# A change to a kernel

A Trainium2 kernel in raw Bass. Each change is traced through the code before it is run; then its result is given, and at the end why.

## The inputs

From the reference program:

~~~python
D_MODEL = 1024
BATCH = 1
SEQ = 512
DEPTH = 1
DEC_BATCH = 8
DEC_SEQ = 16
PAST_LEN = 256
CHUNK = 64
Q_BLOCK = 128
ROPE_THETA = 10000.0
EPS = 1e-6
RET_HEADS = 4
RET_DK = D_MODEL // RET_HEADS
RET_DV = 2 * RET_DK
RET_W_QK = RET_HEADS * RET_DK
RET_W_V = RET_HEADS * RET_DV
DIFF_HEADS = 8
DIFF_DH = D_MODEL // (2 * DIFF_HEADS)
DIFF_DV = 2 * DIFF_DH
DIFF_W_QK = DIFF_HEADS * 2 * DIFF_DH
DIFF_W_V = DIFF_HEADS * DIFF_DV
N_BRANCHES = 2
IN_COLS = 2 * RET_W_QK + 2 * RET_W_V + 2 * DIFF_W_QK + DIFF_W_V + N_BRANCHES * D_MODEL
N_GROUPS = 4
EXPERTS_PER_GROUP = 4
N_EXPERTS = N_GROUPS * EXPERTS_PER_GROUP
TOP_K = 2
D_EXPERT = 512
kernel_name = 'hybrid_retention_diffattn_hmoe_stream_step'
~~~

The reference program's inputs, by name, type and shape:

~~~text
x_prompt: float32 [1, 512, 1024]
x_sample: float32 [8, 16, 1024]
c_prompt: float32 [1, 1024]
c_sample: float32 [8, 1024]
cache_diff_k: float32 [1, 8, 256, 8, 128]
cache_diff_v: float32 [1, 8, 256, 8, 128]
state_ret: float32 [1, 8, 4, 256, 512]
w_ada: float32 [1, 1024, 6144]
b_ada: float32 [1, 6144]
norm1_g: float32 [1, 1024]
w_in: float32 [1, 1024, 11264]
diff_qnorm_g: float32 [1, 64]
diff_knorm_g: float32 [1, 64]
diff_lambda_q1: float32 [1, 64]
diff_lambda_k1: float32 [1, 64]
diff_lambda_q2: float32 [1, 64]
diff_lambda_k2: float32 [1, 64]
diff_subln_g: float32 [1, 128]
w_br_ret: float32 [1, 2048, 1024]
w_br_diff: float32 [1, 1024, 1024]
w_out: float32 [1, 1024, 1024]
norm2_g: float32 [1, 1024]
w_group: float32 [1, 1024, 4]
b_group: float32 [1, 4]
w_expert_router: float32 [1, 1024, 16]
b_expert: float32 [1, 16]
w1: float32 [1, 16, 1024, 512]
w3: float32 [1, 16, 1024, 512]
w2: float32 [1, 16, 512, 1024]
~~~

## The kernel

This version passes the check below. Parts that the changes do not touch are left out, as marked.

~~~python
import math
from contextlib import ExitStack
from typing import NamedTuple
import numpy as np
import concourse.bass as bass
from concourse import mybir
F32 = mybir.dt.float32
F32R = mybir.dt.float32r
I32 = mybir.dt.int32
BF16 = mybir.dt.bfloat16
ALU = mybir.AluOpType
ACT = mybir.ActivationFunctionType
AX = mybir.AxisListType.X
P = 128
D_MODEL = 1024
SEQ = 512
DEC_B = 8
DEC_L = 16
PAST = 256
CHUNK = 64
EPS = 1e-6
NT = (SEQ + DEC_B * DEC_L) // P
NP_T = SEQ // P
KT = D_MODEL // P
RH, RDK, RDV = 4, 256, 512
DH, DDH, DDV = 8, 64, 128
# ... lines 27 to 33 left out
W = 512
# ... lines 35 to 39 left out
        self.nc, self.at, self.end = nc, start, end
    def __call__(self, name, shape, dt, at=None):
# ... lines 42 to 48 left out
class Links:
    def __init__(self, eng, sem, base=0):
        self.eng, self.sem, self.base, self.n = eng, sem, base, 0
    def __call__(self, ins):
        self.n += 1
        ins.then_inc(self.sem, 1)
# ... lines 55 to 92 left out
        self.piece, self.release, self.turn, self.done, self.job = {}, {}, {}, {}, {}
# ... lines 94 to 96 left out
        before = [0] * NT
# ... lines 98 to 105 left out
def retention_order():
# ... lines 107 to 109 left out
    def unit():
        u = next(ada)
        return [("AD", u)], [("SP", u)]
# ... lines 113 to 138 left out
def phase_r(nc, io, K):
# ... lines 140 to 146 left out
    with ExitStack() as ctx:
        sem = lambda name: K.semaphore("r_" + name)
        many = lambda name, n: [sem(f"{name}{i}") for i in range(n)]
        raw, lo, hi = K.ring
        S = nc.alloc_sbuf_tensor_at("r_S", [P, 8, RDV], F32, offset=K.wts_at + 32768)
# ... lines 152 to 161 left out
        tmp = sb("r_tmp", [P, 2, W], F32, at=at_scT)
# ... lines 163 to 180 left out
        st = sb("r_st", [P, 5, 8], F32)
# ... lines 182 to 190 left out
        pj = K.pj
        sm = [ctx.enter_context(nc.psum_tensor(f"r_sm{i}", [P, W], F32)) for i in range(2)]
        X = ctx.enter_context(nc.psum_tensor("r_X", [P, W], F32))
# ... lines 194 to 206 left out
        roped, kd_done, z_done, qz_set = map(sem, ("qk_roped", "kd_done", "z_done", "qz_set"))
# ... lines 208 to 226 left out
        def job_done(eng, *job):
            eng.wait_ge(sm_done, o.job[job] + 1)
        def job_taken(eng, *job):
            eng.wait_ge(sm_free[o.job[job] % 2], o.job[job] // 2 + 1)
# ... lines 231 to 234 left out
        def bank_done(eng, name, t):
            eng.wait_ge(pj_done, o.done[name, t])
        def bank_taken(eng, name, t):
            eng.wait_ge(pj_free[t], o.turn[name, t] + 1)
# ... lines 239 to 245 left out
        def _(sp):
# ... lines 247 to 251 left out
            def load_piece(name, p):
                n, h = o.piece[name, p], int(name[-1])
                if n >= 4:
                    sp.wait_ge(*uses[weights[n // 4 - 1], p])
                if name[:2] == "QK":
                    for c, col in enumerate((COL_RQ, COL_RK)):
                        src = w_in[p * 256:(p + 1) * 256, col + h * RDK:col + (h + 1) * RDK].rearrange("(k r) n -> r k n", k=2)
                        sp.dma_start(raw[:, p, :, c * RDK:(c + 1) * RDK], src).then_inc(loaded[p], 16)
                elif name[:2] == "BR":
                    sp.dma_start(raw[:, p], halves_of(io["w_br_ret"][0], h * RDV)[p]).then_inc(loaded[p], 16)
                else:
                    c0 = {"V": COL_RV + h * RDV, "G": COL_RG + h * RDV, "GR": COL_GATE + h * W, "DQ": COL_DQ, "DK": COL_DK}[name[:-1]]
                    sp.dma_start(raw[:, p], rows_of(w_in, c0)[p]).then_inc(loaded[p], 16)
# ... lines 265 to 279 left out
            def load_S(h, q):
# ... lines 281 to 283 left out
                for j in range(4):
                    d, b = stream(4 * q + j)
                    sp.dma_start(S[:, q % 2 * 4 + j], io["state_ret"][0, b, h, d * P:(d + 1) * P, :]).then_inc(S_in[q % 2], 16)
            def store_S(h, q):
                for j in (2, 3):
                    job_taken(sp, "U", h, 4 * q + j)
                for j in range(4):
                    d, b = stream(4 * q + j)
                    sp.dma_start(io["o_state_s"][0, b, h, d * P:(d + 1) * P, :], S[:, q % 2 * 4 + j]).then_inc(S_out[q % 2], 16)
# ... lines 293 to 415 left out
        def _(act):
# ... lines 417 to 423 left out
            for t in range(NT):
# ... lines 425 to 427 left out
                act.activation(sq[:], x[:, t], ACT.Square, accum_out=st[:, 0, t:t + 1]).then_inc(sumsq_x, 1)
            act.wait_ge(var_x, 1)
            act.activation(st[:, 2, 0:NT], st[:, 1, 0:NT], ACT.Sqrt).then_inc(std_x, 1)
            act.wait_ge(rstd_x, 1)
            for t in range(3):
                act.activation(x[:, t], x[:, t], ACT.Copy, scale=st[:, 3, t:t + 1]).then_inc(xn_done, 1)
            def take_xT(q):
                act.wait_ge(xT_done, q + 1)
                act.activation(xT[quarter(q)], pj[q % 4][:].rearrange("p (k c) -> p k c", c=P), ACT.Copy).then_inc(xT_a, 1)
# ... lines 437 to 447 left out
            def take(name, dst, func, done=None):
                for t in range(NT):
                    bank_done(act, name, t)
                    act.activation(dst(t), pj[t][:], func).then_inc(pj_free[t], 1)
# ... lines 452 to 455 left out
            def squares(h, t):
# ... lines 457 to 463 left out
                act.activation(S_sq[:], bank[:], ACT.Square, accum_out=st[:, 0, t:t + 1]).then_inc(sumsq, 1)
            def take_state(h, d):
# ... lines 466 to 468 left out
                act.activation(S_p[:, d], job_bank("S", h, d)[:], ACT.Copy).then_inc(job_free("S", h, d), 1)
# ... lines 470 to 489 left out
            for h in range(RH + 1):
                first = f"QK{h}" if h < RH else "GR0"
                if h:
# ... lines 493 to 499 left out
                    act.activation(st[:, 2, 0:NT], st[:, 1, 0:NT], ACT.Sqrt).then_inc(std_done, 1)
# ... lines 501 to 550 left out
        def _(dve):
# ... lines 552 to 554 left out
            dve.tensor_scalar(st[:, 1, 0:NT], st[:, 0, 0:NT], 1.0 / D_MODEL, EPS, ALU.mult, ALU.add).then_inc(var_x, 1)
# ... lines 556 to 558 left out
            for t in (3, 4):
                dve.tensor_scalar(x[:, t], x[:, t], st[:, 3, t:t + 1], None, ALU.mult).then_inc(xT_d, 1)
            for q in range(1, 2 * NT, 2):
                dve.wait_ge(xT_done, q + 1)
                dve.tensor_copy(xT[quarter(q)], pj[q % 4][:].rearrange("p (k c) -> p k c", c=P)).then_inc(xT_d, 1)
            def modulate(half):
# ... lines 565 to 580 left out
                for k in range(4 * half, 4 * half + 4):
                    tail = xT[:, k, SEQ:].rearrange("p (b l) -> p b l", l=DEC_L)
                    part = mid[:, k].rearrange("p (b l) -> p b l", l=DEC_L)
# ... lines 584 to 586 left out
                    dve.tensor_tensor(tail, part, both(shf, k), ALU.add).then_inc(h_done, 1)
# ... lines 588 to 592 left out
            def rotate(h, t):
                bank_taken(dve, f"QK{h}", t)
                a = qk[:, t].rearrange("p a (e c) -> p (a e) c", e=2)
                cos = bc(rope[:, t, 0].unsqueeze(1), [P, 4, P])
                sin = bc(rope[:, t, 1].unsqueeze(1), [P, 4, P])
                t1 = tmp[:, 0].rearrange("p (a e c) -> p a e c", a=2, e=2)
                t2 = tmp[:, 1].rearrange("p (a e c) -> p a e c", a=2, e=2)
                ae = qk[:, t].rearrange("p a (e c) -> p a e c", e=2)
                n = h * NT + ROPE_ORDER.index(t)
                if n:
                    dve.wait_ge(roped, n)
                links(dve.tensor_tensor(tmp[:, 0].rearrange("p (a c) -> p a c", a=4), a, cos, ALU.mult))
                links(dve.tensor_tensor(tmp[:, 1].rearrange("p (a c) -> p a c", a=4), a, sin, ALU.mult))
                links.sync()
                dve.tensor_tensor(ae[:, :, 0], t1[:, :, 0], t2[:, :, 1], ALU.subtract)
                dve.tensor_tensor(ae[:, :, 1], t1[:, :, 1], t2[:, :, 0], ALU.add).then_inc(roped, 1)
# ... lines 609 to 618 left out
            def update(h, u):
                job_done(dve, "U", h, u)
                dve.scalar_tensor_tensor(S[:, u % 8], S[:, u % 8], K.g16[:, h:h + 1], job_bank("U", h, u)[:], ALU.mult, ALU.add) \
                   .then_inc(job_free("U", h, u), 1)
            def gated_o(h, t):
                dve.wait_ge(sumsq, h * NT + t + 1)
                if t < NP_T:
                    bank_taken(dve, f"G{h}", t)
                    dve.tensor_tensor(gate[:, t], pj[t][:], gate[:, t], ALU.mult).then_inc(pj_free[t], 1)
# ... lines 628 to 634 left out
            def take_spread(u):
# ... lines 636 to 639 left out
                if unit_cols(u).start // D_MODEL == 4:
                    ins = dve.scalar_tensor_tensor(dst, src, 1.0, g2[0:9, u % 2], ALU.add, ALU.mult)
                else:
                    ins = dve.tensor_copy(dst, src)
                ins.then_inc(job_free("SP", u), 1)
            def add_branch(h, j, t):
                bank_done(dve, f"BR{h}" + "ab"[j], t)
                a = K.acc_ret[:, t, j * W:(j + 1) * W]
                if h == 0:
                    ins = dve.tensor_scalar(a, pj[t][:], st[:, 3, t:t + 1], None, ALU.mult)
                else:
                    ins = dve.scalar_tensor_tensor(a, pj[t][:], st[:, 3, t:t + 1], a, ALU.mult, ALU.add)
                ins.then_inc(pj_free[t], 1)
            dve.wait_ge(rope_in, 32)
            u = 0
            for h in range(RH + 1):
                if h:
# ... lines 657 to 664 left out
                    dve.tensor_scalar(st[:, 1, 0:NT], st[:, 0, 0:NT], 1.0 / RDV, EPS, ALU.mult, ALU.add).then_inc(var_done, 1)
# ... lines 666 to 724 left out
        def _(pe):
# ... lines 726 to 765 left out
            def small(*job):
                n = o.job[job]
                if n >= 2:
                    pe.wait_ge(sm_free[n % 2], n // 2)
                return sm[n % 2]
# ... lines 771 to 795 left out
            def unit(u):
                out = small("AD", u)
                pe.wait_ge(u_in, 16 * (u + 1))
                for k in range(KT):
                    j = k % NH
                    last = pe.matmul(out[32 * j:32 * j + 32, 0:UW], cS[:, k], uraw[:, k], start=(k < NH), stop=(k >= KT - NH))
                last.then_inc(sm_done, 1)
# ... lines 803 to 806 left out
            def turn_qk(h, t):
                pe.wait_ge(roped, h * NT + ROPE_ORDER.index(t) + 1)
# ... lines 809 to 812 left out
            def scores(h, j):
                for t in range(j, NP_T) if j < NP_T else (NP_T,):
                    job_taken(pe, "T", h, t)
                out = small("C", h, j)
                ke = slice(j * P, (j + 1) * P)
                qs = slice(j * P, SEQ) if j < NP_T else ke
                w = qs.stop - qs.start
                for d in range(2):
                    last = pe.matmul(out[:, 0:w], qkT[:, 2 + d, ke], qkT[:, d, qs], start=(d == 0), stop=(d == 1))
                last.then_inc(sm_done, 1)
# ... lines 823 to 950 left out
            project("DQ0", *hT, lambda i: None)
DIFF_GROUPS = ("K0", "V0", "Q1", "K1", "V1", "GD0", "GD1", "BR0", "BR1")
RING_GROUPS = DIFF_GROUPS + ("WO0",)
# ... lines 954 to 959 stand in the diff
    def __init__(self, i):
# ... lines 961 to 977 stand in the diff
        return self.unit(h, 8)
    def stream(self, h, after, every=4, count=DEC_B):
        b = h - self.cache - after
# ... lines 981 to 983 left out
    def s_scored(self, h):
        return self.stream(h, 3)
    def s_turned(self, h):
# ... lines 987 to 992 stand in the diff
        return self.out.index(h) if h in self.out else None
def some(n):
    return n is not None
class Jobs:
    def __init__(self, halves):
        self.number, self.bank, self.turn = {}, {}, {}
        self.count = count = [0, 0, 0]
        def add(bank, *job):
            self.number[job], self.bank[job], self.turn[job] = len(self.number), bank, count[bank]
            count[bank] += 1
# ... lines 1003 to 1011 stand in the diff
                    add(1, "V", i, at.s_valued(h))
                for a in range(2):
                    t = at.rows_turned(h, a)
                    if some(t):
                        add(at.bank[a][t], "T", i, a, t)
                if some(at.out_turned(h)):
                    add(at.out_bank[at.out_turned(h)], "O", i, at.out_turned(h))
                if some(at.turned(h)):
                    add(2, "A", i, at.turned(h))
                if some(at.s_turned(h)):
                    add(0, "B", i, at.s_turned(h))
                if some(at.keys_turned(h)):
                    add(0, "K", i, at.keys_turned(h), 0)
                    add(1, "K", i, at.keys_turned(h), 1)
                if some(at.s_scored(h)):
# ... lines 1027 to 1031 left out
class Experts:
    def __init__(self, nc, io, K, ctx, banks):
        self.io, self.K = io, K
        sem = lambda name: K.semaphore("m_" + name)
# ... lines 1036 to 1039 left out
        at = [base + 49152 + 4096 * p for p in range(3)] + [base + 88064]
# ... lines 1041 to 1043 left out
        at = [hT + 4096 * i for i in range(8)] + [wt + 4096 * i for i in range(4)]
# ... lines 1045 to 1074 left out
        self.U, self.V, self.Y, self.T, self.AT, self.X = banks[0], banks[1], banks[2:4], banks[4:6], banks[6], banks[7]
# ... lines 1076 to 1179 left out
    def run_act(self, act):
        R = self.rounds(act)
        with act.Fori(0, R) as r:
# ... lines 1183 to 1194 left out
            def swish(e):
# ... lines 1196 to 1198 left out
                act.activation(self.su[:], self.U[:], ACT.Silu).then_inc(self.su_done, 1)
# ... lines 1200 to 1242 left out
            def do(ins):
                links(ins)
                links.sync()
# ... lines 1246 to 1395 left out
def phase_d(nc, io, K):
    HH = 4
    U = UNITS
# ... lines 1399 to 1402 left out
    with ExitStack() as ctx:
        sem = lambda name: K.semaphore("d_" + name)
# ... lines 1405 to 1409 left out
        tmp = sb("d_tmp", [P, 2, W], F32)
# ... lines 1411 to 1414 left out
        at = sb.at
        qT0, kT0 = (sb(f"d_{n}T0", [P, HH, NT * P], F32) for n in "qk")
        sg = sb("d_sg", [P, NT, D_MODEL], F32, at=at)
        at = sb.at
        qT1, kT1 = (sb(f"d_{n}T1", [P, HH, NT * P], F32) for n in "qk")
        oT1 = [sb(f"d_oT1_{n}", [P, HH, NT * P], F32R, at=at + j * HH * NT * P * 4) for j, n in enumerate(("hi", "lo"))]
        at = sb.at
        v0 = sb("d_v0", [P, NT, W], F32)
        o1 = sb("d_o1", [P, NT, W], F32, at=at)
        at = sb.at
        rows = [sb(f"d_{n}_rows", [P, NT, W], F32) for n in "qk"]
        oT0 = [sb(f"d_oT0_{n}", [P, HH, NT * P], F32R, at=at + j * HH * NT * P * 4) for j, n in enumerate(("hi", "lo"))]
        qT, kT, v, o, oT = (qT0, qT1), (kT0, kT1), (v0, v1), (o0, o1), (oT0, oT1)
        E = sb("d_E", [P, 3, W], F32)
        at = sb.at
# ... lines 1430 to 1438 left out
        mp = sb("d_mask_p", [P, P + CHUNK], F32)
        ms = sb("d_mask_s", [P, 3 * P], F32)
        st = sb("d_st", [P, 5, NT * 8], F32)
# ... lines 1442 to 1444 left out
        at = K.phase_base + 8192
# ... lines 1446 to 1484 left out
        pj = K.pj
# ... lines 1486 to 1488 left out
        done, free = sem("small_done"), many("small_free", 3)
# ... lines 1490 to 1492 left out
        squared, reduced, roped = map(sem, ("squared", "reduced", "roped"))
# ... lines 1494 to 1503 left out
        counted, total_done, gate_done = sem("counted"), sem("total_done"), sem("gate_done")
# ... lines 1505 to 1507 left out
        group = RING_GROUPS.index
# ... lines 1509 to 1527 left out
        def piece_used(eng, name, p):
            if p < 3:
                eng.wait_ge(used, 3 * group(name) + p + 1)
            else:
                bank_done(eng, name, NT - 1)
        def bank_done(eng, name, t):
            eng.wait_ge(pj_done, group(name) * NT + t + 1)
        def bank_taken(eng, name, t):
            eng.wait_ge(pj_free[t], (group(name) if name != "Q0" else -1) + 2)
        def job_done(eng, *job):
            eng.wait_ge(done, jobs.number[job] + 1)
        def job_taken(eng, *job):
            eng.wait_ge(free[jobs.bank[job]], jobs.turn[job] + 1)
# ... lines 1541 to 1544 left out
        def norm_index(i, a):
            return 2 * i + a
# ... lines 1547 to 1551 left out
        def _(sp):
            def load_piece(name, p):
                if group(name):
                    piece_used(sp, DIFF_GROUPS[group(name) - 1], p)
                sp.dma_start(raw[:, p], piece_source(name, p)).then_inc(loaded[p], 16)
# ... lines 1557 to 1573 left out
            load_piece("K0", 3)
            sp.dma_start(rope[:], io["rope_diff"]).then_inc(rope_in, 16)
            sp.dma_start(gains[:, 0], io["diff_qnorm_g"].broadcast_to([P, DDH])).then_inc(rope_in, 16)
            sp.dma_start(gains[:, 1], io["diff_knorm_g"].broadcast_to([P, DDH])).then_inc(rope_in, 16)
            for j, name in enumerate(("q1", "k1", "q2", "k2")):
                sp.dma_start(lv[:, j], io["diff_lambda_" + name].broadcast_to([P, DDH])).then_inc(lam_in, 16)
            sp.dma_start(lam[:, 5:6], io["csign"]).then_inc(lam_in, 16)
            sp.dma_start(gsub[:], io["diff_subln_g"].broadcast_to([P, DDV])).then_inc(lam_in, 16)
            sp.dma_start(mp[:], io["mask_p"]).then_inc(mask_in, 16)
            sp.dma_start(ms[:], io["mask_s"]).then_inc(mask_in, 16)
            sp.dma_start(io["acc_ret_d"], acc[:]).then_inc(spilled, 16)
# ... lines 1585 to 1592 stand in the diff
                    if some(b) and (b + 1 < DEC_B or i == 0):
                        load_kc(*((i, b + 1) if b + 1 < DEC_B else (1, 0)))
                    j = half.s_valued(s)
                    if some(j) and j + 1 < DEC_B // 2:
                        load_vc(i, j + 1)
                    if half.combined(s) == U - 1:
                        sp.wait_ge(A_done, (i + 1) * U)
                        load_vc(i, 0)
                    if half.rows_turned(s, 1) == NT - 1:
                        sp.wait_ge(roped, (norm_index(i, 1) + 1) * NT)
                        send_rows("k", i, rows[1], krow_out)
                    if name == ("Q1", "GD0")[i] and m == 4:
# ... lines 1605 to 1610 stand in the diff
                    sp.wait_ge(vrow_out, 64)
                    sp.dma_start(acc[:], io["acc_ret_d"]).then_inc(acc_in, 16)
                if name == "BR0" and m == 5:
                    bank_done(sp, "GD1", NT - 1)
                    for p in range(4):
                        sp.dma_start(o_raw[:, p], piece_source("WO1", p)).then_inc(o_loaded[p], 16)
                if name == "BR1" and m == 0:
# ... lines 1618 to 1648 left out
        def _(pool):
            def block_q(i):
# ... lines 1651 to 1653 left out
                for m in range(2):
                    r = slice(m * DDH, (m + 1) * DDH)
                    pool.tensor_copy(qB[r, :, :, m * DEC_L:(m + 1) * DEC_L],
                                     qT[i][r, :, SEQ:].rearrange("p h (b l) -> p b h l", l=DEC_L)).then_inc(qB_done, 1)
# ... lines 1658 to 1663 left out
            for name in RING_GROUPS:
                for p in range(4):
# ... lines 1666 to 1674 left out
                    if p == 1 and name in ("Q1", "GD0"):
                        pool.wait_ge(lo_done, n + 1)
                        block_q(int(name == "GD0"))
# ... lines 1678 to 1683 left out
            moe.run_pool(pool)
        @block.scalar
        def _(act):
            def split_hi(name, p):
# ... lines 1688 to 1706 stand in the diff
                    act.activation(dst(t), pj[t][:], func).then_inc(pj_free[t], 1)
            def take_T(i, a, t):
                job_done(act, "T", i, a, t)
                act.activation((qT, kT)[a][i][:, :, t * P:(t + 1) * P], job_bank("T", i, a, t)[:].rearrange("p (h c) -> p h c", c=P),
                               ACT.Copy).then_inc(job_free("T", i, a, t), 1)
            def exps(i, u, m):
                nk, n = unit_of(u)[2], i * U + u
                act.wait_ge(nmax_done, 2 * n + 2 - m)
                if m == 0 and u >= 2:
                    job_done(act, "A", i, u - 2)
                if m == 1 and n >= 2:
                    act.wait_ge(A_done, n - 1)
                act.activation(exp_of(u, m)[:, 0:nk], job_bank("S", i, u, m)[:, 0:nk], ACT.Exp,
                               bias=sm[:, u % 4, 2 + m:3 + m], accum_out=sm[:, u % 4, 4 + m:5 + m]).then_inc(job_free("S", i, u, m), 1)
            def take_A(i, u):
# ... lines 1722 to 1724 left out
                nk = unit_of(u)[2]
                act.activation(AT[:, 0:nk // P].rearrange("p b c -> p (b c)"), job_bank("A", i, u)[:, 0:nk], ACT.Copy) \
                   .then_inc(job_free("A", i, u), 1)
            def square_o(i, n, x):
                job_taken(act, *(("P", i, n) if n < U else ("V", i, n - U)))
                if i * (U + 4) + n:
                    act.wait_ge(osq, i * (U + 4) + n)
                act.activation(junk[:], x, ACT.Square, accum_out=so[:, 0, n:n + 1]).then_inc(osq, 1)
# ... lines 1733 to 1758 left out
            for s in range(STEPS * len(DIFF_GROUPS)):
                name, m = place(s)
                if m == 0:
                    if name == "V0":
                        take_rows(0, 1)
                    elif name == "Q1":
                        take("V0", lambda t: v0[:, t], ACT.Copy)
                    elif name == "K1":
                        take_rows(1, 0)
                    elif name == "V1":
                        take_rows(1, 1)
                    elif name == "GD0":
                        act.wait_ge(spilled, 16)
                        take("V1", lambda t: v1[:, t], ACT.Copy)
                    elif name == "GD1":
# ... lines 1774 to 1785 stand in the diff
                    split_hi(RING_GROUPS[group(name) + 1], (m - 7) // 5)
                if (name, m) in (("BR0", 17), ("BR1", 4), ("BR1", 9), ("BR1", 14)):
                    p = 0 if name == "BR0" else m // 5 + 1
                    act.wait_ge(o_loaded[p], 16)
                    act.activation(o_hi[:, p], o_raw[:, p], ACT.Copy).then_inc(o_hi_done, 1)
# ... lines 1791 to 1803 stand in the diff
                    if some(half.s_valued(s - 2)):
                        j = half.s_valued(s - 2)
                        square_o(i, U + j, o[i][:, NP_T, j * P:(j + 1) * P])
                    if some(half.keys_turned(s)):
                        take_keys(i, half.keys_turned(s))
                    if some(half.out_turned(s)):
                        take_O(i, half.out_turned(s))
                    if some(half.s_scored(s - 2)):
# ... lines 1812 to 1818 left out
            def square_x(t, j):
# ... lines 1820 to 1823 left out
                act.activation(squares[:], K.x1[:, t, half_of(j)], ACT.Square, accum_out=gst[:, j, t:t + 1]).then_inc(x1_sq, 1)
# ... lines 1825 to 1861 left out
        def _(dve):
            links = Links(dve, link)
            def do(ins):
                links(ins)
                links.sync()
            def constants_ready():
                dve.wait_ge(rope_in, 3 * 16)
                do(dve.tensor_scalar(gains[:, 0], gains[:, 0], SCALE, None, ALU.mult))
                for a in range(2):
                    for m in range(2):
                        for e in range(2):
                            h32 = slice(e * 32, (e + 1) * 32)
                            links(dve.tensor_tensor(tabs[:, a, :, m, h32], rope[:, :, m],
                                                    bc(gains[:, a, h32].unsqueeze(1), [P, NT, 32]), ALU.mult))
            def lambda_sums():
# ... lines 1877 to 1881 left out
                for a in range(2):
                    last = dve.tensor_reduce(lam[:, a:a + 1], lv[:, 2 * a], AX, ALU.add)
                last.then_inc(lam_sum, 1)
            def lambdas():
                dve.wait_ge(lam_exp, 1)
                do(dve.tensor_tensor(lam[:, 4:5], lam[:, 3:4], lam[:, 2:3], ALU.subtract))
                do(dve.tensor_scalar(lam[:, 4:5], lam[:, 4:5], LAM_INIT, None, ALU.subtract))
# ... lines 1889 to 1902 stand in the diff
                n = norm_index(i, a) * NT + t
                bank_taken(dve, "QK"[a] + str(i), t)
                x = rows[a][:, t].rearrange("p (g c) -> p g c", c=DDH)
                xx = rows[a][:, t].rearrange("p (g e c) -> p g e c", e=2, c=32)
                t1, t2 = (tmp[:, m].rearrange("p (g e c) -> p g e c", e=2, c=32) for m in range(2))
                if n:
                    dve.wait_ge(roped, n)
                for m in range(2):
                    links(dve.tensor_tensor(tmp[:, m].rearrange("p (g c) -> p g c", c=DDH), x,
                                            bc(tabs[:, a, t, m].unsqueeze(1), [P, 8, DDH]), ALU.mult))
                links.sync()
                dve.tensor_tensor(xx[:, :, 0], t1[:, :, 0], t2[:, :, 1], ALU.subtract)
                do(dve.tensor_tensor(xx[:, :, 1], t1[:, :, 1], t2[:, :, 0], ALU.add))
                dve.tensor_tensor(x, x, bc(st[:, 3, t * 8:(t + 1) * 8].unsqueeze(2), [P, 8, DDH]), ALU.mult).then_inc(roped, 1)
            def maximum(i, u, m):
                job_done(dve, "S", i, u, m)
                dve.tensor_reduce(sm[:, u % 4, 2 + m:3 + m], job_bank("S", i, u, m)[:, 0:unit_of(u)[2]], AX, ALU.max, negate=True) \
                   .then_inc(nmax_done, 1)
            def combine(i, u):
                nk, c = unit_of(u)[2], sm[:, u % 4]
# ... lines 1923 to 1935 left out
                dve.tensor_scalar(o[i][:, t, h * P:(h + 1) * P], job_bank("P", i, u)[:, 0:P], sm[:, u % 4, 6:7], None, ALU.mult) \
                   .then_inc(job_free("P", i, u), 1)
            def s_maxima(i, b):
# ... lines 1939 to 1941 left out
                dve.tensor_reduce(sms[:, 1:2], job_bank("C", i, b)[:, 0:KEYS], AX, ALU.max, negate=True).then_inc(snmax_done, 1)
# ... lines 1943 to 1947 left out
            def s_fold(i, b):
# ... lines 1949 to 1955 left out
                dve.tensor_reduce(ATs[:, e, :, :, e * DEC_L:(e + 1) * DEC_L],
                                  job_bank("B", i, b)[:, 0:KEYS].rearrange("p (g h m l) -> p g h l m", h=HH, m=2, l=DEC_L),
                                  AX, ALU.add).then_inc(job_free("B", i, b), 1)
# ... lines 1959 to 1970 stand in the diff
                    x, n = o[i][:, t, h * P:(h + 1) * P], t * HH + h
                    ins = dve.scalar_tensor_tensor(x, x, so[:, 3, n:n + 1], gsub[:], ALU.mult, ALU.mult)
                ins.then_inc(normed, 1)
            def lo_O(i, t):
                dve.wait_ge(oT_hi_done, i * NT + t + 1)
                src, his, los = job_bank("O", i, t)[:], oT[i][0], oT[i][1]
                if t < NP_T:
                    s = (slice(None), slice(None), slice(t * P, (t + 1) * P))
# ... lines 1979 to 1983 left out
            constants_ready()
            for s in range(STEPS * len(DIFF_GROUPS)):
                name, m = place(s)
# ... lines 1987 to 1995 stand in the diff
                        combine(i, half.combined(s))
                    if some(half.s_valued(s)):
                        s_take_o(i, half.s_valued(s))
                    if some(half.s_scored(s - 3)):
                        s_scale(i, half.s_scored(s - 3))
                    if some(half.out_turned(s)):
                        lo_O(i, half.out_turned(s))
                    if some(half.s_turned(s)):
                        s_fold(i, half.s_turned(s))
# ... lines 2005 to 2031 stand in the diff
                        dve.wait_ge(gate_done, t + 1)
                        dve.tensor_tensor(sg[:, t, 0:W], pj[t][:], sg[:, t, 0:W], ALU.mult).then_inc(pj_free[t], 1)
                    dve.wait_ge(acc_in, 16)
                    for t in range(NT):
                        bank_taken(dve, "BR0", t)
                        dve.tensor_tensor(acc[:, t, 0:W], acc[:, t, 0:W], sg[:, t, 0:W], ALU.add).then_inc(fin, 1)
            def merge(t):
                bank_done(dve, "BR1", t)
                bank_taken(dve, "GD1", t)
                dve.tensor_tensor(sg[:, t, W:], pj[t][:], sg[:, t, W:], ALU.mult).then_inc(pj_free[t], 1)
                bank_taken(dve, "BR1", t)
                dve.tensor_tensor(acc[:, t, W:], acc[:, t, W:], sg[:, t, W:], ALU.add).then_inc(fin, 1)
            def lo_merged(t):
                for a in range(2):
                    k = slice(4 * a, 4 * a + 4)
# ... lines 2047 to 2049 left out
            def add_out(t, j):
# ... lines 2051 to 2054 left out
                dve.tensor_tensor(gated[:, j], pj[b][:], gt1[:, kind(t), half_of(j)], ALU.mult).then_inc(pj_free[b], 1)
# ... lines 2056 to 2058 left out
            def norm_x(t):
# ... lines 2060 to 2062 left out
                dve.tensor_scalar(gst[:, 2, c], gst[:, 4, c], 1.0 / D_MODEL, EPS, ALU.mult, ALU.add).then_inc(x1_var, 1)
# ... lines 2064 to 2111 left out
            dve.tensor_reduce(Atot[:], Asum[:, 0:NT].rearrange("p t e -> p e t"), AX, ALU.add).then_inc(assigned, 1)
# ... lines 2113 to 2141 left out
        def _(pe):
            def small(*job):
                b, n = jobs.bank[job], jobs.turn[job]
                if n:
                    pe.wait_ge(free[b], n)
                return B[b]
            def turn_rows(i, a, t):
                pe.wait_ge(roped, norm_index(i, a) * NT + t + 1)
                out = small("T", i, a, t)
# ... lines 2151 to 2165 stand in the diff
                out = small("A", i, u)
                for j in range(nk // P):
                    last = pe.transpose(out[:, j * P:(j + 1) * P], E[:, u % 2, j * P:(j + 1) * P], K.ident[:])
                last.then_inc(done, 1)
            def values(i, u):
                t, h, nk = unit_of(u)
                job_taken(pe, "A", i, u)
                for j in range(t + 1):
                    bank_taken(pe, f"V{i}", j)
                out = small("P", i, u)
                for j in range(t + 1):
                    last = pe.matmul(out[:, 0:P], AT[:, j], v[i][:, j, h * P:(h + 1) * P], start=(j == 0), stop=(j == t))
                last.then_inc(done, 1)
            def turn_keys(i, b):
                pe.wait_ge(kc_in, (i * DEC_B + b + 1) * 16)
                for k in range(2):
                    out = small("K", i, b, k)
                    for h in range(HH):
                        last = pe.transpose(out[:, h * P:(h + 1) * P], kc[:, k, h * P:(h + 1) * P], K.ident[:])
                    last.then_inc(done, 1)
            def s_scores(i, b):
# ... lines 2187 to 2197 left out
                pe.matmul(out[:, PAST:KEYS], ms[r, b % 2 * P:(b % 2 + 1) * P], ms[r, 2 * P:3 * P], start=False, stop=True).then_inc(done, 1)
            def s_turn(i, b):
# ... lines 2200 to 2203 left out
                last.then_inc(done, 1)
            def s_values(i, j):
# ... lines 2206 to 2208 left out
                bank_taken(pe, f"V{i}", NP_T)
                out = small("V", i, j)
# ... lines 2211 to 2216 left out
                last.then_inc(done, 1)
            def turn_out(i, t):
                pe.wait_ge(normed, i * NT + t + 1)
                out = small("O", i, t)
                for h in range(HH):
                    last = pe.transpose(out[:, h * P:(h + 1) * P], o[i][:, t, h * P:(h + 1) * P], K.ident[:])
                last.then_inc(done, 1)
# ... lines 2224 to 2232 stand in the diff
                        s_values(i, half.s_valued(s))
                    for a in range(2):
                        if some(half.rows_turned(s, a)):
                            turn_rows(i, a, half.rows_turned(s, a))
                    if some(half.out_turned(s)):
                        turn_out(i, half.out_turned(s))
                    if some(half.turned(s)):
                        turn(i, half.turned(s))
                    if some(half.s_turned(s)):
                        s_turn(i, half.s_turned(s))
                    if some(half.keys_turned(s)):
                        turn_keys(i, half.keys_turned(s))
                    if some(half.s_scored(s)):
                        s_scores(i, half.s_scored(s))
            def step(name, k, t):
                g, p, kk = group(name), k // 2, k % 2
# ... lines 2249 to 2311 left out
            for k in range(HH):
                if k % 2 == 0:
                    pe.wait_ge(lo_done, piece_number("BR1", k // 2) + 1)
# ... lines 2315 to 2318 left out
            for t in range(NT):
                for k in range(HH, KT):
                    if t == 0 and k % 2 == 0:
                        pe.wait_ge(lo_done, piece_number("BR1", k // 2) + 1)
# ... lines 2323 to 2412 left out
def program(nc, io, stop=None):
    with ExitStack() as ctx:
# ... lines 2415 to 2421 left out
        K.pj = [ctx.enter_context(nc.psum_tensor(f"pj{i}", [P, W], F32)) for i in range(NT)]
# ... lines 2423 to 2426 left out
        sb.at = K.hT_at = K.wts_at + 49152
# ... lines 2428 to 2460 left out
~~~

## The check

Each version is built for the chip and then run in the instruction-level simulator with its race detector on. The run must end, and the outputs must be finite and agree with the reference within bounds. A version can fail by a data race, a semaphore race, a deadlock, NaN or inf, wrong values, a read of memory that it has not written, or a refusal by the build. The simulator fills memory that was never written with NaN and refuses most reads of bytes that still belong to an earlier tile.

## Change 1, to the kernel above

~~~diff
--- before.py
+++ after.py
@@ -954,6 +954,7 @@
 STEPS = KT * NT
 BETWEEN = -2
 UNITS = NP_T * 4
+O_NORM = 205, 211, 217, 223, 229
 def place(h):
     return DIFF_GROUPS[h // STEPS], h % STEPS // 2 if h % 2 == 0 else BETWEEN
 class Attention:
@@ -961,17 +962,17 @@
         self.i = i
         self.first, self.period = ((84, 4), (194, 3))[i]
         self.cache = (152, 246)[i]
-        self.turns = ((20, 24, 28, 32, 36), (158, 162, 170, 178, 186))[i], ((60, 64, 68, 72, 76), (188, 190, 192, 196, 198))[i]
+        self.turns = ((34, 38, 42, 46, 50), (158, 162, 170, 178, 186))[i], ((64, 68, 72, 76, 80), (188, 190, 192, 196, 198))[i]
         self.out = ((248, 252, 256, 264, 272), (280, 282, 284, 286, 302))[i]
         self.bank = (((0, 1, 2, 0, 1), (2, 0, 1, 2, 0)), ((1,) * NT, (0, 1, 2, 0, 1)))[i]
         self.out_bank = ((1,) * NT, (0, 2, 0, 2, 1))[i]
     def unit(self, h, after):
         u = h - self.first - after
         return u // self.period if u >= 0 and u % self.period == 0 and u // self.period < UNITS else None
-    def scored(self, h, m):
-        return self.unit(h, 1 - m)
+    def scored(self, h):
+        return self.unit(h, 0)
     def combined(self, h):
-        return self.unit(h, 3)
+        return self.unit(h, 2)
     def turned(self, h):
         return self.unit(h, 6)
     def valued(self, h):
@@ -987,6 +988,9 @@
         return self.stream(h, 9)
     def s_valued(self, h):
         return self.stream(h, 17, 8, DEC_B // 2)
+    def rows_squared(self, h, a):
+        t = h - STEPS * RING_GROUPS.index(("K0", "V0", "K1", "V1")[2 * self.i + a]) - 2
+        return t // 2 if 0 <= t < 2 * NT and t % 2 == 0 else None
     def rows_turned(self, h, a):
         return self.turns[a].index(h) if h in self.turns[a] else None
     def out_turned(self, h):
@@ -1003,9 +1007,9 @@
         for h in range(STEPS * len(DIFF_GROUPS)):
             for at in halves:
                 i = at.i
-                for m in (1, 0):
-                    if some(at.scored(h, m)):
-                        add(m, "S", i, at.scored(h, m), m)
+                if some(at.scored(h)):
+                    for m in (1, 0):
+                        add(m, "S", i, at.scored(h), m)
                 if some(at.valued(h)):
                     add(2, "P", i, at.valued(h))
                 if some(at.s_valued(h)):
@@ -1585,8 +1589,6 @@
             load_kc(0, 0)
             for s in range(STEPS * len(DIFF_GROUPS)):
                 name, m = place(s)
-                if m % 5 == 4 and (name != "BR1" or m < 10):
-                    load_piece(RING_GROUPS[group(name) + 1], m // 5)
                 for half in halves:
                     i = half.i
                     b = half.keys_turned(s)
@@ -1605,6 +1607,8 @@
                         for t in range(NT):
                             bank_taken(sp, f"V{i}", t)
                         send_rows("v", i, v[i], vrow_out)
+                if s % 10 == 9 and (name != "BR1" or s % STEPS < 20):
+                    load_piece(RING_GROUPS[group(name) + 1], s % STEPS // 10)
                 if name == "BR0" and m == 4:
                     job_done(sp, "O", 0, NT - 1)
                     job_done(sp, "V", 1, DEC_B // 2 - 1)
@@ -1688,19 +1692,20 @@
                 act.wait_ge(loaded[p], 16 * (group(name) + (p == 3)))
                 act.activation(hi[:, p], raw[:, p], ACT.Copy).then_inc(hi_done, 1)
             def take_rows(i, a):
-                n = norm_index(i, a)
                 if i and a:
                     act.wait_ge(krow_out, 32)
                 for t in range(NT):
-                    job = n * NT + t
                     if (i, a) != (0, 0):
                         bank_done(act, "QK"[a] + str(i), t)
-                    if job >= 2:
-                        act.wait_ge(reduced, job - 1)
-                    if n and t < 2:
-                        act.wait_ge(roped, n * NT)
-                    act.activation(tmp[:, t % 2], pj[t][:], ACT.Square).then_inc(squared, 1)
                     act.activation(rows[a][:, t], pj[t][:], ACT.Copy).then_inc(pj_free[t], 1)
+            def square_rows(i, a, t):
+                job = norm_index(i, a) * NT + t
+                bank_taken(act, "QK"[a] + str(i), t)
+                if job >= 2:
+                    act.wait_ge(reduced, job - 1)
+                if t < 2 and job >= NT:
+                    act.wait_ge(roped, job - t)
+                act.activation(tmp[:, t % 2], rows[a][:, t], ACT.Square).then_inc(squared, 1)
             def take(name, dst, func):
                 for t in range(NT):
                     bank_done(act, name, t)
@@ -1774,12 +1779,12 @@
                         take("GD0", lambda t: sg[:, t, 0:W], ACT.Copy)
                     elif name == "BR0":
                         take("GD1", lambda t: sg[:, t, W:], ACT.Sigmoid)
-                        for t in range(NT):
-                            bank_taken(act, "GD0", t)
-                            act.activation(sg[:, t, 0:W], sg[:, t, 0:W], ACT.Sigmoid).then_inc(gate_done, 1)
+                if name == "BR0" and 6 <= m < 6 + NT:
+                    bank_taken(act, "GD0", m - 6)
+                    act.activation(sg[:, m - 6, 0:W], sg[:, m - 6, 0:W], ACT.Sigmoid).then_inc(gate_done, 1)
                 if m == 2:
                     split_hi(name, 3)
-                if s == 6:
+                if s == 14:
                     act.wait_ge(lam_sum, 1)
                     act.activation(lam[:, 2:4], lam[:, 0:2], ACT.Exp).then_inc(lam_exp, 1)
                 elif m in (7, 12, 17) and (name != "BR1" or m < 17):
@@ -1791,13 +1796,15 @@
                 for half in halves:
                     i = half.i
                     for a in range(2):
+                        if some(half.rows_squared(s, a)):
+                            square_rows(i, a, half.rows_squared(s, a))
                         if some(half.rows_turned(s, a)):
                             take_T(i, a, half.rows_turned(s, a))
                     if some(half.turned(s)):
                         take_A(i, half.turned(s))
-                    for a in (1, 0):
-                        if some(half.scored(s, a)):
-                            exps(i, half.scored(s, a), a)
+                    if some(half.scored(s)):
+                        for a in (1, 0):
+                            exps(i, half.scored(s), a)
                     if some(half.valued(s - 3)):
                         n = half.valued(s - 3)
                         square_o(i, n, o[i][:, n // HH, n % HH * P:(n % HH + 1) * P])
@@ -1889,14 +1896,14 @@
                 do(dve.tensor_scalar(lam[:, 7:8], lam[:, 4:5], -1.0, 1.0, ALU.mult, ALU.add))
                 do(dve.tensor_tensor(lam[:, 7:8], lam[:, 7:8], lam[:, 5:6], ALU.mult))
                 do(dve.tensor_tensor(lam[:, 6:7], lam[:, 7:8], lam[:, 4:5], ALU.add))
-            def head_squares(i, a):
-                n = norm_index(i, a)
-                for t in range(NT):
-                    dve.wait_ge(squared, n * NT + t + 1)
-                    dve.tensor_reduce(st[:, 0, t * 8:(t + 1) * 8], tmp[:, t % 2].rearrange("p (g c) -> p g c", c=DDH),
-                                      AX, ALU.add).then_inc(reduced, 1)
-                dve.wait_ge(reduced, (n + 1) * NT)
-                do(dve.tensor_scalar(st[:, 1], st[:, 0], 1.0 / DDH, EPS, ALU.mult, ALU.add))
+            def head_squares(i, a, t):
+                job = norm_index(i, a) * NT + t
+                dve.wait_ge(squared, job + 1)
+                ins = dve.tensor_reduce(st[:, 0, t * 8:(t + 1) * 8], tmp[:, t % 2].rearrange("p (g c) -> p g c", c=DDH), AX, ALU.add)
+                ins.then_inc(reduced, 1)
+                if t == NT - 1:
+                    dve.wait_ge(reduced, job + 1)
+                    do(dve.tensor_scalar(st[:, 1], st[:, 0], 1.0 / DDH, EPS, ALU.mult, ALU.add))
             def head_root(i, a):
                 rsqrt_bits(dve, links, st[:, 3], st[:, 1], st[:, 4])
             def rotate(i, a, t):
@@ -1959,12 +1966,9 @@
             def s_take_o(i, j):
                 job_done(dve, "V", i, j)
                 dve.tensor_copy(o[i][:, NP_T, j * P:(j + 1) * P], job_bank("V", i, j)[:, 0:P]).then_inc(job_free("V", i, j), 1)
-            def o_variance(i, part):
-                w = (slice(0, U), slice(U, U + 4))[part]
+            def o_variance(i, w):
                 dve.wait_ge(osq, i * (U + 4) + w.stop)
                 do(dve.tensor_scalar(so[:, 1, w], so[:, 0, w], 1.0 / DDV, EPS, ALU.mult, ALU.add))
-            def o_norm_root(i, part):
-                w = (slice(0, U), slice(U, U + 4))[part]
                 rsqrt_bits(dve, links, so[:, 3, w], so[:, 1, w], so[:, 4, w])
             def o_norm(i, t):
                 for h in range(HH):
@@ -1987,9 +1991,9 @@
                 norm = {"K0": (0, 0), "V0": (0, 1), "K1": (1, 0), "V1": (1, 1)}.get(name)
                 for half in halves:
                     i = half.i
-                    for a in (1, 0):
-                        if some(half.scored(s, a)):
-                            maximum(i, half.scored(s, a), a)
+                    if some(half.scored(s)):
+                        for a in (1, 0):
+                            maximum(i, half.scored(s), a)
                     if some(half.valued(s)):
                         take_o(i, half.valued(s))
                     if some(half.combined(s)):
@@ -2005,27 +2009,27 @@
                     b = half.s_scored(s)
                     if some(b):
                         s_maxima(i, b)
-                        if b == 0:
-                            o_variance(i, 0)
-                        elif b == 1:
-                            o_norm_root(i, 0)
-                        elif b < 2 + NP_T:
-                            o_norm(i, b - 2)
+                        if i and b == 2:
+                            o_variance(i, slice(0, U))
+                        elif i and 3 <= b < 3 + NP_T:
+                            o_norm(i, b - 3)
                     if half.s_valued(s - 4) == DEC_B // 2 - 1:
-                        o_variance(i, 1)
-                        o_norm_root(i, 1)
-                        o_norm(i, NP_T)
+                        o_variance(i, slice(U if i else 0, U + 4))
+                        if i:
+                            o_norm(i, NP_T)
+                    if i == 0 and s in O_NORM:
+                        o_norm(0, O_NORM.index(s))
                 if norm:
-                    if m == 0:
-                        head_squares(*norm)
-                    elif m == 1:
+                    if 1 <= m <= NT:
+                        head_squares(*norm, m - 1)
+                    if m == NT + 1:
                         head_root(*norm)
                     elif m == 2 and name == "K0":
                         lambda_sums()
-                    elif m == 12 and name == "K0":
+                    elif m == 16 and name == "K0":
                         lambdas()
-                    elif 3 <= m <= 11 and m % 2:
-                        rotate(*norm, (m - 3) // 2)
+                    elif 7 <= m <= 15 and m % 2:
+                        rotate(*norm, (m - 7) // 2)
                 if name == "BR1" and m == 0:
                     for t in range(NT):
                         bank_done(dve, "BR0", t)
@@ -2151,15 +2155,18 @@
                 for h in range(HH):
                     last = pe.transpose(out[:, h * P:(h + 1) * P], rows[a][:, t, h * P:(h + 1) * P], K.ident[:])
                 last.then_inc(done, 1)
-            def scores(i, u, m):
+            def scores(i, u):
                 t, h, nk = unit_of(u)
                 pe.wait_ge(mask_in, 2 * 16)
                 job_taken(pe, "T", i, 0, t)
                 for j in range(t + 1):
                     job_taken(pe, "T", i, 1, j)
-                out, part = small("S", i, u, m), slice(m * DDH, (m + 1) * DDH)
-                pe.matmul(out[:, 0:nk], qT[i][part, h, t * P:(t + 1) * P], kT[i][part, h, 0:nk], start=True, stop=False)
-                pe.matmul(out[:, nk - CHUNK:nk], mp[part, 0:P], mp[part, P:P + CHUNK], start=False, stop=True).then_inc(done, 1)
+                out = [small("S", i, u, m) for m in range(2)]
+                part = [slice(m * DDH, (m + 1) * DDH) for m in range(2)]
+                for m in (1, 0):
+                    pe.matmul(out[m][:, 0:nk], qT[i][part[m], h, t * P:(t + 1) * P], kT[i][part[m], h, 0:nk], start=True, stop=False)
+                for m in (1, 0):
+                    pe.matmul(out[m][:, nk - CHUNK:nk], mp[part[m], 0:P], mp[part[m], P:P + CHUNK], start=False, stop=True).then_inc(done, 1)
             def turn(i, u):
                 nk = unit_of(u)[2]
                 pe.wait_ge(A_done, i * U + u + 1)
@@ -2224,9 +2231,8 @@
             def attend(s):
                 for half in halves:
                     i = half.i
-                    for m in (1, 0):
-                        if some(half.scored(s, m)):
-                            scores(i, half.scored(s, m), m)
+                    if some(half.scored(s)):
+                        scores(i, half.scored(s))
                     if some(half.valued(s)):
                         values(i, half.valued(s))
                     if some(half.s_valued(s)):
~~~

### Trace

1. The hunks in order.
 - O_NORM is added.
 - `turns` for half 0 move to (34..50) and (64..80). `scored` is fused at offset 0, `combined` goes from 3 to 2, `rows_squared` is new.
 - Jobs adds S jobs in pairs on banks 1 and 0.
 - SP: `load_piece` moves from even steps 8,18,28,38 to 9,19,29,39, after the half loop.
 - ACT: `take_rows` only copies to `rows`. `square_rows` writes `tmp`, increments `squared`. The GD0 sigmoids are spread over BR0 m=6..10. The lambda Exp moves from s=6 to s=14.
 - DVE: `head_squares` is per tile, `head_root` is at m=6, `rotate` at m=7..15, `lambdas` at m=16. `o_variance` and `o_norm` are rescheduled.
 - PE: `scores` issues both maps, interleaved, into two banks.

2. Step numbers. STEPS = 8*5 = 40. `place(h)` gives m = h%40//2 for even h and -2 for odd h. `rows_squared` for (0,0) has t = h-2, so h = 2,4,6,8,10 give t = 0..4, with m = 1..5. DVE `head_squares(*norm, m - 1)` runs at the same m. For (0,1) h = 42..50, for (1,0) 122..130, for (1,1) 162..170. Both sides agree.

3. Is `tmp` safe between squares and rotations? Job 5 (t=0) waits `reduced` >= 4 and `roped` >= 5. The fifth rotation follows the fifth reduction, so job 4's read of slot 0 is over. Job 6 waits `reduced` >= 5 and `roped` >= 5. Job 7 waits `reduced` >= 6, which covers job 5 in slot 0. The ACT read of `rows` after its own write is covered by `bank_taken(act, ...)`: for Q0 the value is -1+2 = 1, for K0 it is 2. DVE's in-place write of `rows` follows `squared` through `head_squares`. These are all ordered.

4. Rotation against turning. Rotations of (0,0) fall at 14,18,22,26,30, turns at 34..50. (0,1) rotates at 54..70 and turns at 64..80. (1,0) rotates at 134..150 and turns from 158. (1,1) rotates at 174,178,182,186,190 and turns at 188,190,192,196,198. Every rotation precedes its turn, and `pe.wait_ge(roped, ...)` guards it. First scores are at 84 and 194, after keys 64 and 188. No cycle appears here.

5. PE scores. `small("S", i, u, 0)` and `small(..., 1)` take banks 0 and 1. The `start` matmuls go to different banks, so neither clears the other's bits; the Trainium skill's PSUM page limits the clearing to the written bank. `done` is raised for m=1 then m=0, the order in which Jobs numbers them. DVE and ACT also consume 1 then 0. The numbering holds.

6. SP loads. s=9 loads piece 0, s=19 piece 1, s=29 piece 2, s=39 piece 3. BR1 keeps only 9 and 19, matching m<10 before. ACT's split of the next group's piece 0 is at m=7 (s=14), after the load at 9. At BR0, the waits of s=288 concern jobs at 272 and 287, before the load at 289. This closes on those numbers.

7. Norm of o. For half 0 the variance comes when `s_valued(s - 4)` is 3: 152+17+24+4 = 197, waiting `osq` >= 20. The norms are at 205..229, before the turns at 248. Half 1's variance of the first 16 is past 246+3, so it cannot overwrite `so[:, 3]` before 229. DVE takes half 1's P jobs after 197, and ACT's squares wait on those through `job_taken`. Ordered.

8. Sigmoids. s = 292..300 in BR0 cover t = 0..4, and DVE waits `gate_done` t+1 at BR1 m=0. Each tile gets one sigmoid, so this is complete.

9. The lambda move on ACT. The lines read `if s == 14:` with the Exp, followed by `elif m in (7, 12, 17) and (name != "BR1" or m < 17):` with `split_hi(RING_GROUPS[group(name) + 1], (m - 7) // 5)`. Which m has s=14? `place(14)` gives ("K0", 7). With s=6, m was 3 and the two branches never met. Now the first branch is taken and the `elif` is skipped, so `split_hi("V0", 0)` is never issued. No other printed call makes it: `split_hi(name, 3)` is for piece 3 only.

10. What goes with that call? Its body is `act.wait_ge(loaded[p], 16 * (group(name) + (p == 3)))` and the write of `hi[:, 0]` with `.then_inc(hi_done, 1)`. So three things vanish: the wait for `loaded[0]` >= 16, V0's high part of piece 0, and one `hi_done` increment.

11. Following the count. K0's four splits give `hi_done` = 4 (the last at s=4). V0 piece 0 should give 5. Instead V0 piece 1 at s=24 gives 5, after waiting only on `loaded[1]`. The lines in which the low part is formed and waits on `hi_done` are left out. With the cumulative numbering used for `lo_done` (`n + 1`), the waiter for V0 piece 0 passes on piece 1's increment. It then reads `raw[:, 0]`, whose DMA from SP completes on `loaded[0]`, which ACT never waited for. The Trainium skill's DMA page says nothing orders two DMAs but their completion semaphores. No printed wait on `loaded[0]` orders that read after the DMA write, though the omitted lines may wait on `loaded` themselves.

12. Does it get as far as hanging? Each later piece waits for the split after it: V0 piece 3 (split at 42) passes at Q1 piece 0's split, s=54, before its use at k=6 (s=70). A middle group behaves likewise. `hi[:, 0]` still holds K0's high part, so high plus low still sums nearly to V0's weight, and values alone would degrade rather than break. At the end, the last split of WO0 leaves `hi_done` one short, and the last waiter never passes. A hang follows at the end of phase d if nothing is reported before.

13. Remaining check: `lam_sum` is raised at DVE s=4, since `if m == NT + 1` is false and the `elif m == 2` is reached; ACT's wait at 14 is met. `lambdas` at m=16 is not shadowed by `7 <= m <= 15`.

14. Weighing. The lost split of V0 piece 0 is certain on every schedule. Its first effect, in groups K0/V0, is the read of `raw[:, 0]` with no printed wait on `loaded[0]`. The hang through the short `hi_done` count comes much later, near WO0. Both rest partly on left-out waits. The forecast is a failure, with the data race met first and a deadlock as the near alternative.

Verdict before the run: it fails with a data race (chance of passing: 3 in 100).

### Result

The version deadlocked.

~~~text
DeadlockException: Deadlock detected!
simulate(): machine quiescent with 24 timeline(s) still parked — deadlock:
  core 0 I-10856: parked on SemWait { wait: SyncWait { sync_type: semaphore, id: 156, ant_name: Some("d_out_done"), wait_mode: sem_ge_imm, wait_value: Some(2), wait_reg: None }, receive_overhead_ns: 11 }
  core 0 I-15094: parked on SemWait { wait: SyncWait { sync_type: semaphore, id: 105, ant_name: Some("d_w_lo_done"), wait_mode: sem_ge_imm, wait_value: Some(37), wait_reg: None }, receive_overhead_ns: 29 }
  core 0 I-6140: parked on SemWait { wait: SyncWait { sync_type: semaphore, id: 161, ant_name: Some("d_h2_done"), wait_mode: sem_ge_imm, wait_value: Some(2), wait_reg: None }, receive_overhead_ns: 0 }
  core 0 I-7092: parked on SemWait { wait: SyncWait { sync_type: semaphore, id: 104, ant_name: Some("d_w_hi_done"), wait_mode: sem_ge_imm, wait_value: Some(37), wait_reg: None }, receive_overhead_ns: 35 }
[cut]
~~~

## Trying a fix

Step 9 of the trace found this fault. The one lost `hi_done` increment likely leaves the printed wait for `d_w_hi_done` >= 37 one short, at the last piece as in step 12; `d_w_lo_done` >= 37 likely follows from it. The message is cut after four waits.

~~~diff
--- before.py
+++ after.py
@@ -1788,5 +1788,5 @@
                     act.wait_ge(lam_sum, 1)
                     act.activation(lam[:, 2:4], lam[:, 0:2], ACT.Exp).then_inc(lam_exp, 1)
-                elif m in (7, 12, 17) and (name != "BR1" or m < 17):
+                if m in (7, 12, 17) and (name != "BR1" or m < 17):
                     split_hi(RING_GROUPS[group(name) + 1], (m - 7) // 5)
                 if (name, m) in (("BR0", 17), ("BR1", 4), ("BR1", 9), ("BR1", 14)):
~~~

At `s == 14` ACT now issues both the Exp and `split_hi("V0", 0)`, so V0's high part and its increment return. Every other step keeps its calls. `lam_sum` is raised from DVE's s=4, and SP loads the piece at s=9, so neither wait should close a cycle. The main risk is a second fault in the moved rotations, norms or score pairs that the short count hid, likely only in left-out lines. Chance of passing: 88 in 100.

The patched version passed the check.

The run confirms that issuing both the Exp and `split_hi("V0", 0)` at s=14 ends the deadlock; the patched version was not run on a chip. It cures the fault and gives up no part of the change. That 37 belongs to the last piece, and that the low-part wait follows from the high-part one, remain guesses at left-out lines. Moving the Exp to a step between DVE's `lambda_sums` (s=4) and its `lambdas` (s=32) whose m is in no split list should mend it too.

## Why change 1 failed

A wait for at least a count can pass only when enough increments are issued, and an increment in a skipped `elif` arm is never issued; the rule comes from the code. Before the change `s == 6` gave m = 3, so the two arms never met. A chip would be harmed too: the Trainium skill's page on debugging hangs names unsatisfiable semaphore waits as a cause (not run).

The trace in hindsight. Steps 9 and 10 hold, and step 12 followed the fault to a hang. Step 14 then ranked wrongly: "The forecast is a failure, with the data race met first". Step 11 rested that race on how the low-part reader waits, which was assumed; the run reported a deadlock. The lost increment was certain from `.then_inc(hi_done, 1)` and the skipped arm, while the race was only possible, so the hang should have led.

Step 12 also misplaces a split: V0 piece 3 is issued at `m == 2`, which is s=44, not 42. Its use at s=70 still comes after Q1 piece 0's split at s=54, so the argument stands.

Step 11's "K0's four splits give `hi_done` = 4" is not shown by the printed code. The threshold `16 * (group(name) + (p == 3))` is 0 for K0's pieces 0 to 2, so their loads are not counted on `loaded` here, and their splits may not be counted on `hi_done` either. In that case `hi_done` is 1 after K0, and 37 would be the count of WO0's fourth piece. One increment is lost on either count.

To carry over. When a step constant moves in an `if` that heads an `elif` chain, map the new value through the step function and test it against every later arm. If an arm with a counted increment is skipped, follow the count to the last waiter and rank that hang above a race that rests on an assumed wait.
